# A change to a kernel

A Trainium2 kernel in Tile. Each change is traced through the code before it is run; then its result is given, and at the end why.

## The inputs

From the reference program:

~~~python
D_MODEL = 1024
BATCH = 1
SEQ = 256
DEPTH = 2
A_HEADS = 4
A_HEAD_DIM = 128
D_A = A_HEADS * A_HEAD_DIM
CHUNK = 128
B_GROUPS = 4
D_B = D_MODEL - D_A
B_CONV = 3
D_IN_AB = 2 * D_A + 3 * D_B
D_RNN = D_MODEL
LRU_HEADS = 8
LRU_HEAD_DIM = D_RNN // LRU_HEADS
C_CONV = 4
LRU_C = 8.0
N_GROUPS = 4
EXPERTS_PER_GROUP = 8
N_EXPERTS = N_GROUPS * EXPERTS_PER_GROUP
TOP_K = 2
D_EXPERT = 512
MOE_BLOCK = 128
N_EVEN = (DEPTH + 1) // 2
N_ODD = DEPTH // 2
EPS = 1e-6
POOL_WINDOWS = (2, 4, 8, 16)
POOL_GROUPS = len(POOL_WINDOWS)
POOL_GROUP_DIM = D_MODEL // 8
POOL_DIM = POOL_GROUPS * POOL_GROUP_DIM
POOL_WMAX = max(POOL_WINDOWS)
HEAD_DIM = 64
N_Q_HEADS = D_MODEL // 128
N_KV_HEADS = 2
GQA_GROUP = N_Q_HEADS // N_KV_HEADS
ATTN_DIM = N_Q_HEADS * HEAD_DIM
KV_DIM = N_KV_HEADS * HEAD_DIM
WINDOW = 128
BLOCK = 128
ROPE_THETA = 500000.0
ROT_DIM = HEAD_DIM // 4
N_BRANCHES = 2
IN_DIM = POOL_DIM + ATTN_DIM + 2 * KV_DIM + N_BRANCHES * D_MODEL
D_FF = 2816
def setup_inputs(seed=0):
    out = dict(first_inputs(seed))
    for name, value in second_inputs(seed + 1).items():
        if name != "x":
            out[name + "_2"] = value
    return out
def setup_inputs(seed=0):
    import zlib
    import numpy as np
    out = dict(_drawn_inputs(seed))
    spreads = {}
    factors = {'c_b_a': 8.0,
     'c_b_x': 5.849,
     'moe_b_rg': 4.089,
     'q_norm_2': 8.0,
     'k_norm_2': 8.0,
     'sinks_2': 46.118}
    for name, (base, spread) in spreads.items():
        noise = np.random.default_rng([zlib.crc32(name.encode()), seed]).standard_normal(out[name].shape)
        drawn = base * np.exp(spread * noise) if base else spread * noise
        out[name] = __import__('jax').numpy.asarray(drawn.astype(out[name].dtype))
    for name, factor in factors.items():
        out[name] = (out[name] * factor).astype(out[name].dtype)
    return out
~~~

## The kernel

This version passes the check below. Parts that the changes do not touch are left out, as marked.

~~~python
import math
from contextlib import ExitStack
from itertools import cycle
import numpy as np
import concourse.bass as bass
import concourse.tile as tile
from concourse import mybir
from concourse.bass import ds
from concourse._compat import with_exitstack
F32 = mybir.dt.float32
F32R = mybir.dt.float32r
BF16 = mybir.dt.bfloat16
I32 = mybir.dt.int32
AF = mybir.ActivationFunctionType
OP = mybir.AluOpType
AX = mybir.AxisListType
PSUM = bass.MemoryType.PSUM
D = 1024
T = 256
NB = T // 128
KT = D // 128
NE, NG, EPG = 32, 4, 8
CAP = 64
DE = 512
DFF = 2816
EPS = 1e-6
CH = 2048
NEG = -1.0e30
GELU_C = 0.044715
GELU_S = math.sqrt(2.0 / math.pi)
POOL_WINDOWS = (2, 4, 8, 16)
PADW = 16
SLOTS = {"ring": 5, "kx": 7, "ws": 3, "k8": 6, "s2": 5, "s1": 10}
LRU_ORDER = [(0, 0), (0, 1), (0, 2), (1, 0), (0, 3), (0, 4), (0, 5), (1, 1), (0, 6), (0, 7)] + [(1, j) for j in range(2, 8)]
COLS = {}
ROWS = {}
CONSTS = {}
def _lay(table, items):
    at = 0
    for name, n in items:
        table[name] = (at, n)
        at += n
    return at
N_COLS = _lay(COLS, [("mix0", 8), ("ffn0", 8), ("mix1", 8), ("ffn1", 8)]
              + [(f"{n}{l}", 8) for l in range(2) for n in ("f1_", "mx_", "f2_")]
              + [("a_ln", 4), ("bconv", 12), ("cconv", 32), ("cconvb", 8), ("cba", 8), ("cbx", 8),
                 ("clam", 8), ("pscale0", 4), ("pscale1", 4)])
N_ROWS = _lay(ROWS, [("rb0", 36), ("rb1", 36), ("qk0", 128), ("qk1", 128), ("sink0", 8), ("sink1", 8)])
N_CONSTS = _lay(CONSTS, [("ident", 128), ("mask", 256), ("iota", CAP), ("wg", 4), ("we", 32), ("cos", 16),
                         ("sin", 16), ("inv", 64), ("tri", 128), ("causal", 128)])
N_KEPT = CONSTS["tri"][0]
@with_exitstack
def build(ctx: ExitStack, tc: tile.TileContext, i, out, until=None):
    nc = tc.nc
    V, S, P, G = nc.vector, nc.scalar, nc.tensor, nc.gpsimd
    keep = ctx.enter_context(tc.tile_pool(name="keep", bufs=1))
    pool = ctx.enter_context(tc.tile_pool(name="pool", bufs=1))
    psum = ctx.enter_context(tc.tile_pool(name="psum", bufs=4, space=PSUM))
    ctx.enter_context(tc.manual_schedule())
    def k8(shape, name, dt=F32, tag="k8"):
        return pool.tile(shape, dt, name=name, tag=tag, bufs=SLOTS[tag])
    def s2(shape, name, dt=F32):
        return pool.tile(shape, dt, name=name, tag="s2", bufs=SLOTS["s2"])
    def s1(shape, name, dt=F32):
        return pool.tile(shape, dt, name=name, tag="s1", bufs=SLOTS["s1"])
    def tiny(shape, name, dt=F32, bufs=2):
        return pool.tile(shape, dt, name=name, bufs=bufs)
    def pair_k8(name, shape):
        return tuple(k8(shape, f"{name}{q}", F32R) for q in ("h", "l"))
    X = keep.tile([128, NB, D], F32, name="X")
    colt = keep.tile([128, N_COLS], F32, name="colt")
    cst = keep.tile([128, N_KEPT], F32, name="cst")
    rowt = keep.tile([128, N_ROWS], F32, name="rowt")
# ... lines 74 to 79 left out
    mhalf = keep.tile([128, 20], F32, name="mhalf")
    V.memset(mhalf, -0.5)
    warm = keep.tile([128, 1], F32, name="warm")
    S.activation(warm, mhalf[:, 0:1], AF.Tanh)
    def spread(t, ap, n):
        nc.sync.dma_start(t, bass.AP(tensor=ap.tensor, offset=ap.offset, ap=[[0, 128], [1, n]]))
    def col(name, j=None):
        a, w = COLS[name]
        return colt[:, a:a + w] if j is None else colt[:, a + j:a + j + 1]
    def row(name):
        a, w = ROWS[name]
        return rowt[:, a:a + w]
    def const(name):
        a, w = CONSTS[name]
        return cst[:, a:a + w]
    ident = const("ident")
    ones_b = keep.tile([128, 128], BF16, name="ones_b")
    V.memset(ones_b, 1.0)
    tri_b = keep.tile([128, 128], BF16, name="tri_b")
    def rsqrt(o, v):
        G.tensor_tensor(o, v, mhalf[:, :v.shape[-1]], OP.pow)
    class Stream:
        def __init__(self, ap, tags):
            self.ap, self.tags = ap, tags
            self.at, self.tiles = 0, []
        def ahead(self, n):
            while len(self.tiles) < min(n, self.ap.shape[0]):
                t = k8([128, CH], "wchunk", tag=next(self.tags))
                part = CH if self.tiles else CH // 2
                for c in range(0, CH, part):
                    nc.sync.dma_start(t[:, c:c + part], self.ap[len(self.tiles)][:, c:c + part])
                self.tiles.append(t)
        def units(self, width):
            c, a = divmod(self.at, CH)
            self.ahead(c + 1)
            self.at += width
            return self.tiles[c][:, a:a + width]
    class Pipe:
        def __init__(self):
            self.live, self.done = [], set()
        def add(self, gen):
            self.live.append(gen)
        def step(self):
            live, self.live = self.live, []
            self.live = [g for g in live if next(g, self) is not self] + self.live
        def until(self, *keys):
            while not self.done.issuperset(keys):
                self.step()
        def drain(self):
            while self.live:
                self.step()
            self.done.clear()
    pipe = Pipe()
    class Split:
        def __init__(self, stream):
            self.stream = stream
            self.left = (stream.ap.shape[0] * CH - stream.at) // 1024
            self.q = []
        def start(self, n):
            lo = []
            while len(self.q) < n and self.left:
                self.left -= 1
                w = self.stream.units(1024)
                g = k8([128, 2, 1024], "wsplit", F32R, tag="ws")
                S.activation(g[:, 0, :], w, AF.Copy)
                lo.append((g, w))
                self.q.append((g[:, 0, :], g[:, 1, :]))
            return lo
        def end(self, lo):
            for g, w in lo:
                V.tensor_tensor(g[:, 1, :], w, g[:, 0, :], OP.subtract)
        def fill(self, n):
            self.end(self.start(n))
        def __call__(self, held=0):
            if not self.q:
                self.fill(1)
            g = self.q.pop(0)
            lo = self.start(SLOTS["ws"] - 1 - held)
            pipe.step()
            self.end(lo)
            return g
    def bank(tag):
        return psum.tile([128, 512], F32, name=tag)
    def wst(o, w, x, nk, wcol=0):
        for k in range(nk):
            c = wcol + k * 128
            wh, wl = w[0][:, c:c + 128], w[1][:, c:c + 128]
            xh, xl = x[0][:, k, :], x[1][:, k, :]
            P.matmul(o, wh, xh, start=k == 0, stop=False)
            P.matmul(o, wh, xl, start=False, stop=False)
            P.matmul(o, wl, xh, start=False, stop=k == nk - 1)
    def tst(outs, b, x, k, w, wcols, first, last):
        sl = slice(b * 128, (b + 1) * 128)
        for n, (xi, wi) in enumerate(((0, 0), (0, 1), (1, 0))):
            for o, (c0, c1) in zip(outs, wcols):
                P.matmul(o, x[xi][:, k, sl], w[wi][:, c0:c1], start=first and n == 0, stop=last and n == 2)
    HALVES = ((0, 512), (512, 1024))
    def acc_banks():
        return [[bank("A") for _ in range(2)] for _ in range(NB)]
    class Update:
        def __init__(self, add=lambda b, h: None, late=lambda: None):
            self.add, self.late = add, late
    def acc_update(acc, scale, late):
        def add(b, h):
            xs = X[:, b, h * 512:(h + 1) * 512]
            V.scalar_tensor_tensor(xs, acc[b][h], scale, xs, OP.mult, OP.add)
        return Update(add, late)
    def split_evac(hi, lo, src, scale):
        S.activation(hi, src, AF.Copy, scale=scale)
        V.scalar_tensor_tensor(lo, src, scale, hi, OP.mult, OP.subtract)
    def split_sb(hi, lo, src):
        S.activation(hi, src, AF.Copy)
        V.tensor_tensor(lo, src, hi, OP.subtract)
    def squares(ss, b):
        for h in range(2):
            scr = s2([128, 512], "scr")
            S.activation(scr, X[:, b, h * 512:(h + 1) * 512], AF.Square, scale=D ** -0.5, accum_out=ss[:, h:h + 1])
    def inv_rms(r, ss):
        v = tiny([128, 1], "v")
        V.tensor_scalar(v, ss[:, 0:1], ss[:, 1:2], EPS, OP.add, OP.add)
        rsqrt(r, v)
    def transposed(b, h):
        p = bank("B")
        for k in range(4):
            P.transpose(p[:, k * 128:(k + 1) * 128], X[:, b, (4 * h + k) * 128:(4 * h + k + 1) * 128], ident)
        return p
    def normed(upd, gain, w):
        xt = pair_k8("xt", [128, KT, T])
        rs = tiny([128, NB], "rs")
        ss = tiny([128, NB, 2], "ssb")
        for b in range(NB):
            ps = []
            for h in range(2):
                upd.add(b, h)
                ps.append(transposed(b, h))
            if b == 0:
                upd.late()
            xs = [x[:, :, b * 128:(b + 1) * 128] for x in xt]
            ts = {}
            for n in range(5):
                if n < 4:
                    k = slice(2 * n, 2 * n + 2)
                    ts[n] = s1([128, 2, 128], "xs")
                    V.tensor_tensor(ts[n], ps[n // 2][:, (n % 2) * T:(n % 2 + 1) * T].rearrange("p (k t) -> p k t", k=2),
                                    col(gain)[:, k, None].to_broadcast([128, 2, 128]), OP.mult)
                    S.activation(xs[0][:, k, :], ts[n], AF.Copy)
                if n > 0:
                    k = slice(2 * n - 2, 2 * n)
                    V.tensor_tensor(xs[1][:, k, :], ts[n - 1], xs[0][:, k, :], OP.subtract)
            if b == 1:
                w.fill(2)
            squares(ss[:, b, :], b)
        for b in range(NB):
            inv_rms(rs[:, b:b + 1], ss[:, b, :])
        def over():
            p = bank("B")
            for b in range(NB):
                P.transpose(p[:, b * 128:(b + 1) * 128], rs[:, b:b + 1].to_broadcast([128, 128]), ident)
            r = s1([128, T], "rt")
            S.activation(r, p[:, :T], AF.Copy)
            return r
        return xt, rs, over
    def gelu2(x, n):
        t = (s2 if n > T else s1)([128, n], "gel")
        S.activation(t, x, AF.Square)
        yield
        V.scalar_tensor_tensor(t, t, 1.0 / GELU_C, x, OP.add, OP.mult)
        yield
        S.activation(t, t, AF.Tanh, scale=GELU_S * GELU_C)
        yield
        V.scalar_tensor_tensor(x, t, 1.0, x, OP.add, OP.mult)
    def out_tail(acc, y, gs, ks):
        def mm(n, b):
            tst(acc[b], b, *y(ks[n]), gs[n], HALVES, False, n == 1)
        for n, b in ((0, 0), (1, 0), (0, 1)):
            mm(n, b)
        return lambda: mm(1, 1)
    def out_product(y, w, nk, scale):
        acc = acc_banks()
        for k in range(nk - 2):
            g = w()
            pipe.until(("y", k))
            for b in range(NB):
                tst(acc[b], b, y, k, g, HALVES, k == 0, False)
        gs = [w(), w(1)]
        pipe.until(*[("y", k) for k in range(nk)])
        late = out_tail(acc, lambda k: (y, k), gs, (nk - 2, nk - 1))
        pipe.drain()
        return acc_update(acc, scale, late)
    def v_like(w, banks, xt, cols, per):
        for k in range(0, KT, per):
            g = w()
            for kk in range(per):
                for b in range(NB):
                    tst([banks[b]], b, xt, k + kk, g, ((kk * cols, (kk + 1) * cols),), k + kk == 0, k + kk == KT - 1)
    def mixer_ab(upd):
        st = Stream(i["w_ab"], RING1)
# ... lines 277 to 279 left out
        ws = s2([128, 4, 128], "ws")
# ... lines 281 to 310 left out
        def prepare():
            V.tensor_copy(tri_b, tri[:, 0, :])
            V.tensor_tensor(ws, ws, tri[:, 1:2, :].to_broadcast([128, 4, 128]), OP.mult)
            V.tensor_tensor(rr, rt, rt, OP.mult)
            yield
        def u_work(f, p):
            V.tensor_tensor(u[:, f, :], p[:, :T], rt, OP.mult)
            yield
            yield from gelu2(u[:, f, :], T)
        def gates_work(f, ps):
            gc = s1([128, T], "gc")
            cp = s1([128, T + 2], "cp")
# ... lines 323 to 336 left out
            for b in range(NB):
                P.matmul(q[:, b * 128:(b + 1) * 128], vn[:, b, f * 128:(f + 1) * 128], ws[:, f, :], start=True, stop=True)
            yield
            m = s1([128, T], "mx")
            V.scalar_tensor_tensor(m.rearrange("p (b t) -> p b t", b=NB), q[:, :T].rearrange("p (b t) -> p b t", b=NB),
                                   col("a_ln", f), wsb[:, f:f + 1, :].to_broadcast([128, NB, 128]), OP.mult, OP.add)
            V.scalar_tensor_tensor(m, u[:, f, :], 0.5, m, OP.mult, OP.mult)
            V.tensor_tensor(cv, cv, ps[2][:, :T], OP.mult)
            yield
            for n, src in enumerate((m, cv)):
# ... lines 347 to 356 left out
        for f in range(4):
            ps = []
            for n in range(3):
                p = bank("A" if n == 0 else "B")
                wst(p[:, :T], w(), xt, KT)
                ps.append(p)
                if n == 0:
                    pipe.add(gates_work(f, ps))
            if f == 2:
                pipe.add(lru_consts())
        return out_product(y, w, KT, 1.0)
    def log_sigmoid(ls):
        n = KT
        z, u, a = (tiny([128, n], f"ls{q}", bufs=1) for q in range(3))
        lam = col("clam")
        V.tensor_scalar(z, lam, -1.0, None, OP.mult)
        V.tensor_tensor(z, z, lam, OP.max)
        yield
        S.activation(u, z, AF.Exp, scale=-1.0)
        yield
        V.tensor_scalar(a, u, 2.0, None, OP.add)
# ... lines 378 to 388 left out
    def lru_consts():
        ls = tiny([128, KT], "ls", bufs=1)
        yield from log_sigmoid(ls)
        yield
        V.tensor_scalar(lru[0], ls, 4.0, None, OP.mult)
        V.tensor_scalar(lru[1], ls, -2.0, None, OP.mult)
        V.tensor_scalar(lru[2], col("cba"), 0.5, None, OP.mult)
        V.tensor_scalar(lru[3], col("cbx"), 0.5, None, OP.mult)
    lru = [keep.tile([128, KT], F32, name=f"lru{n}") for n in range(4)]
    def mixer_rglru(upd):
        ls4, lsm2, hba, hbx = lru
        st = Stream(i["w_c"], RING1)
        wax = st.units(CH)
        w = Split(st)
        w.fill(1)
        xt, rs, over = normed(upd, "mix1", w)
        aa, tt, gx, gt = (k8([128, KT, T], n) for n in ("aa", "tt", "gx", "gt"))
        def r_work(j, p):
            xp = s1([128, T + 3], "xp")
            G.memset(xp[:, 0:3], 0.0)
            V.tensor_tensor(xp[:, 3:], p[:, :T], rt, OP.mult)
            xr = s1([128, T], "xr")
            V.tensor_scalar(xr, xp[:, 0:T], col("cconv", j), col("cconvb", j), OP.mult, OP.add)
            for k in (1, 2, 3):
                V.scalar_tensor_tensor(xr, xp[:, k:k + T], col("cconv", 8 * k + j), xr, OP.mult, OP.add)
            yield
            q = bank("A")
            P.matmul(q[:, :T], wax[:, j * 256:j * 256 + 128], xr, start=True, stop=True)
            P.matmul(q[:, T:], wax[:, j * 256 + 128:j * 256 + 256], xr, start=True, stop=True)
            yield
            t, a, g = tt[:, j, :], aa[:, j, :], gx[:, j, :]
            S.activation(t, q[:, :T], AF.Tanh, scale=0.5, bias=hba[:, j:j + 1])
            S.activation(g, q[:, T:], AF.Tanh, scale=0.5, bias=hbx[:, j:j + 1])
            S.activation(a, t, AF.Exp, scale=ls4[:, j:j + 1], bias=ls4[:, j:j + 1])
            S.activation(t, t, AF.Tanh, scale=lsm2[:, j:j + 1], bias=lsm2[:, j:j + 1])
            yield
            V.scalar_tensor_tensor(g, g, 1.0, xr, OP.add, OP.mult)
            G.tensor_scalar(a, a, 1.0, None, OP.add)
            G.tensor_tensor(a, a, t, OP.mult)
            pipe.done.add(("r", j))
            d = s1([128, T], "d")
            G.tensor_scalar(d, a, -1.0, 2.0, OP.mult, OP.add)
            G.tensor_scalar(a, a, -1.0, 1.0, OP.mult, OP.add)
            G.tensor_tensor(g, g, d, OP.mult)
        def g_work(j, p):
            V.tensor_tensor(gt[:, j, :], p[:, :T], rt, OP.mult)
            yield
            yield from gelu2(gt[:, j, :], T)
            pipe.done.add(("g", j))
        def roots():
            while not pipe.done.issuperset(("r", j) for j in range(KT)):
                yield
            for h in range(2):
                S.activation(tt[:, 4 * h:4 * h + 4, :], tt[:, 4 * h:4 * h + 4, :], AF.Sqrt)
            for j in range(KT):
                pipe.add(y_work(j))
                if j % 2:
                    yield
# ... lines 447 to 460 left out
        for part, j in LRU_ORDER:
            p = bank("B")
            wst(p[:, :T], w(), xt, KT)
            if rt is None:
                rt = over()
            pipe.add((g_work if part else r_work)(j, p))
            if (part, j) == (0, KT - 1):
                pipe.add(roots())
        y = pair_k8("xt", [128, KT, T])
        pipe.done.add("y")
        return out_product(y, w, KT, 1.0)
    def moe(l, upd):
        st = Stream(i["w_moe"][l].rearrange("e c p n -> (e c) p n"), RING1)
        xT = k8([128, KT, T], "xT")
        wr = tiny([128, KT, 36], "wr", bufs=1)
        G.dma_start(wr, i["w_r"][l])
        x = pair_k8("x", [128, NB, D])
        Gt = tiny([128, NB, NE], "Gt", bufs=1)
        rk = tiny([128, NB, NE], "rk", bufs=1)
        rn = tiny([128, NB], "rn", bufs=1)
        mc = tiny([128, 1], "mc", I32, bufs=1)
        gain = f"ffn{l}"
        st.ahead(SLOTS["ring"] + SLOTS["kx"])
        gates = route(l, upd, x, xT, wr, Gt, rk, rn, mc)
        def between():
            gates()
            overflow(l, xT, gain, Gt, rk, rn, mc)
        return experts(st, x, gain, Gt, rk, between)
    def route(l, upd, x, xT, wr, Gt, rk, rn, mc):
        def sm(shape, name, dt=F32):
            return tiny(shape, name, dt, bufs=1)
        gain = col(f"ffn{l}")
        L = sm([128, NB, 36], "L")
        def x_lo(b):
            V.scalar_tensor_tensor(x[1][:, b, :], X[:, b, :], rn[:, b:b + 1], x[0][:, b, :], OP.mult, OP.subtract)
        bias = row(f"rb{l}")
        G.tensor_tensor(wr, wr, gain[:, :, None].to_broadcast([128, KT, 36]), OP.mult)
        for b in range(NB):
            sl = slice(b * 128, (b + 1) * 128)
            for h in range(2):
                upd.add(b, h)
                pr = transposed(b, h).rearrange("p (k t) -> p k t", k=4)
                if h:
                    V.tensor_copy(xT[:, 4:8, sl], pr)
                else:
                    S.activation(xT[:, 0:4, sl], pr, AF.Copy)
            if b == 0:
                upd.late()
            ss = tiny([128, 2], "ss")
            squares(ss, b)
            inv_rms(rn[:, b:b + 1], ss)
            p = bank("B")
            for k in range(KT):
                P.matmul(p[:, :36], xT[:, k, sl], wr[:, k, :], start=k == 0, stop=k == KT - 1)
            V.scalar_tensor_tensor(L[:, b, :], p[:, :36], rn[:, b:b + 1], bias, OP.mult, OP.add)
            S.activation(x[0][:, b, :], X[:, b, :], AF.Copy, scale=rn[:, b:b + 1])
            if b == 0:
                x_lo(b)
        def first_max(src, n, wname, m, oh, tmp, red):
            bc = [128, NB, n]
            V.tensor_reduce(m, src, AX.X, OP.max)
            V.tensor_tensor(tmp, src, m[:, :, None].to_broadcast(bc), OP.is_equal)
            V.tensor_tensor(tmp, tmp, const(wname)[:, None, :].to_broadcast(bc), OP.mult)
            V.tensor_reduce(red, tmp, AX.X, OP.max)
            V.tensor_tensor(oh, tmp, red[:, :, None].to_broadcast(bc), OP.is_equal)
        gl = L[:, :, 0:4]
        gm, red = sm([128, NB], "gm"), sm([128, NB], "red")
        ohg, tg = sm([128, NB, 4], "ohg"), sm([128, NB, 4], "tg")
        first_max(gl, 4, "wg", gm, ohg, tg, red)
        V.tensor_scalar(ohg, ohg, -NEG, NEG, OP.mult, OP.add)
        em = sm([128, NB, NE], "em")
        V.tensor_tensor(em.rearrange("p b (g e) -> p b g e", g=NG), L[:, :, 4:36].rearrange("p b (g e) -> p b g e", g=NG),
                        ohg[:, :, :, None].to_broadcast([128, NB, NG, EPG]), OP.add)
        m1, m2 = sm([128, NB], "m1"), sm([128, NB], "m2")
        o1, o2, te = sm([128, NB, NE], "o1"), sm([128, NB, NE], "o2"), sm([128, NB, NE], "te")
        first_max(em, NE, "we", m1, o1, te, red)
        V.scalar_tensor_tensor(em, o1, 4.0 * NEG, em, OP.mult, OP.add)
        first_max(em, NE, "we", m2, o2, te, red)
        A = sm([128, NB, NE], "Ab", BF16)
        V.tensor_tensor(A, o1, o2, OP.add)
        x_lo(1)
        p = bank("B")
        P.matmul(p[:, 0:NE], tri_b, A[:, 0, :], start=True, stop=True)
        P.matmul(p[:, NE:2 * NE], ones_b, A[:, 0, :], start=True, stop=False)
        P.matmul(p[:, NE:2 * NE], tri_b, A[:, 1, :], start=False, stop=True)
        P.matmul(p[:, 2 * NE:3 * NE], ones_b, A[:, 0, :], start=True, stop=False)
        P.matmul(p[:, 2 * NE:3 * NE], ones_b, A[:, 1, :], start=False, stop=True)
        pr = p[:, :2 * NE].rearrange("p (b e) -> p b e", b=NB)
        V.scalar_tensor_tensor(rk, pr, 1.0, A, OP.add, OP.mult)
        V.tensor_scalar(rk, rk, -1.0, None, OP.add)
        mx = sm([128, 1], "mxc")
        V.tensor_reduce(mx, p[:, 2 * NE:3 * NE], AX.X, OP.max)
        V.tensor_copy(mc, mx)
        return lambda: gates(L, gm, m1, m2, o1, o2, te, Gt, sm)
    def gates(L, gm, m1, m2, o1, o2, te, Gt, sm):
        eg = sm([128, NB, 4], "eg")
        V.tensor_tensor(eg, L[:, :, 0:4], gm[:, :, None].to_broadcast([128, NB, 4]), OP.subtract)
        S.activation(eg, eg, AF.Exp)
        gp = sm([128, NB], "gp")
        V.tensor_reduce(gp, eg, AX.X, OP.add)
        V.reciprocal(gp, gp)
        dl, th = sm([128, NB], "dl"), sm([128, NB], "thr")
        V.tensor_tensor(dl, m1, m2, OP.subtract)
        S.activation(th, dl, AF.Tanh, scale=0.5)
        hp, g1, g2 = sm([128, NB], "hp"), sm([128, NB], "g1"), sm([128, NB], "g2")
        V.tensor_scalar(hp, gp, 0.5, None, OP.mult)
        V.tensor_tensor(th, th, hp, OP.mult)
        V.tensor_tensor(g1, hp, th, OP.add)
        V.tensor_tensor(g2, hp, th, OP.subtract)
        bc = [128, NB, NE]
        V.tensor_tensor(Gt, o1, g1[:, :, None].to_broadcast(bc), OP.mult)
        V.tensor_tensor(te, o2, g2[:, :, None].to_broadcast(bc), OP.mult)
        V.tensor_tensor(Gt, Gt, te, OP.add)
    def experts(st, x, gain, Gt, rk, between):
        SG, XG, ST, GC, HT, DN = {}, {}, {}, {}, {}, {}
        NP = NE // 2
        def slots(g):
            s = s2([128, NB, 4, CAP], "slots", F32R)
            for b in range(NB):
                V.tensor_tensor(s[:, b], const("iota")[:, None, :].to_broadcast([128, 4, CAP]),
                                rk[:, b, 4 * g:4 * g + 4, None].to_broadcast([128, 4, CAP]), OP.is_equal)
            SG[g] = s.rearrange("p b e s -> p b (e s)")
            XG[g] = k8([128, KT, T], "xg")
        def gather(g, k0, k1, both=False):
            for k in range(k0, k1, 2):
                p = bank("B")
                for kk in range(2):
                    o = p[:, kk * T:(kk + 1) * T]
                    for h in range(2):
                        for b in range(NB):
                            P.matmul(o, x[h][:, b, (k + kk) * 128:(k + kk + 1) * 128], SG[g][:, b, :],
                                     start=b == 0 and h == 0, stop=b == 1 and h == 1)
                for kk in range(2):
                    src = p[:, kk * T:(kk + 1) * T]
                    if both and kk:
                        V.tensor_scalar(XG[g][:, k + kk, :], src, col(gain, k + kk), None, OP.mult)
                    else:
                        S.activation(XG[g][:, k + kk, :], src, AF.Copy, scale=col(gain, k + kk))
        def slots_T(n):
            g, c = n // 2, (n % 2) * 128
            p = bank("B")
            s = SG[g].bitcast(F32)
            for b in range(NB):
                P.transpose(p[:, b * 128:(b + 1) * 128], s[:, b, c:c + 128], ident)
            for j in range(2):
                for b in range(NB):
                    P.matmul(p[64 * j:64 * j + 64, T:T + 1], s[:, b, c + 64 * j:c + 64 * j + 64],
                             Gt[:, b, 2 * n + j:2 * n + j + 1], start=b == 0, stop=b == NB - 1)
            ST[n] = s1([128, T], "sT", F32R)
            S.activation(ST[n], p[:, :T], AF.Copy)
            GC[n] = tiny([128, 1], "gcol")
            V.tensor_scalar(GC[n], p[:, T:T + 1], 0.5, None, OP.mult)
        def gate_up(n):
            g, c = n // 2, (n % 2) * 128
            pg = [bank("A"), bank("A")]
            for k in range(KT):
                for j in range(2):
                    for h in range(2):
                        P.matmul(pg[h][64 * j:64 * j + 64, :], XG[g][:, k, c + 64 * j:c + 64 * j + 64],
                                 st.units(512), start=k == 0, stop=k == KT - 1)
            t = s2([128, DE], "th")
            S.activation(t, pg[0], AF.Tanh, scale=0.5)
            V.scalar_tensor_tensor(t, t, 1.0, pg[0], OP.add, OP.mult)
            V.tensor_tensor(t, t, pg[1], OP.mult)
            HT[n] = t
        def hid_T(n):
            p = bank("B")
            for k in range(4):
                P.transpose(p[:, k * 128:(k + 1) * 128], HT[n][:, k * 128:(k + 1) * 128], ident)
            hT = s2([128, 4, 128], "hT")
            S.activation(hT[:, 0:2], p[:, 0:256].rearrange("p (k s) -> p k s", k=2), AF.Copy)
            V.tensor_copy(hT[:, 2:4], p[:, 256:512].rearrange("p (k s) -> p k s", k=2))
            HT[n] = hT
        def down(n):
            hT = HT[n]
            pd = [bank("A"), bank("A")]
            for k in range(4):
                for j in range(2):
                    for h in range(2):
                        P.matmul(pd[h][64 * j:64 * j + 64, :], hT[:, k, 64 * j:64 * j + 64], st.units(512),
                                 start=k == 0, stop=k == 3)
            ye = k8([128, 2, D], "ye", F32R)
            y = (ye[:, 0, :], ye[:, 1, :])
            for h in range(2):
                sl = slice(h * 512, (h + 1) * 512)
                split_evac(y[0][:, sl], y[1][:, sl], pd[h], GC[n])
            DN[n] = y
        def scatter(n, tag="B"):
            y = DN[n]
            def add(b, h):
                p = bank(tag)
                sl = slice(h * 512, (h + 1) * 512)
                for q in range(2):
                    P.matmul(p, ST[n][:, b * 128:(b + 1) * 128], y[q][:, sl], start=q == 0, stop=q == 1)
                V.tensor_tensor(X[:, b, sl], X[:, b, sl], p, OP.add)
            return Update(add)
        slots(0)
        gather(0, 0, KT, both=True)
        between()
        for n in range(NP):
            gate_up(n)
            slots_T(n)
            if n:
                upd = scatter(n - 1)
                for b in range(NB):
                    for h in range(2):
                        upd.add(b, h)
            g = n // 2 + 1
            if 2 * g < NP and n % 2 == 0:
                slots(g)
            hid_T(n)
            if 2 * g < NP:
                gather(g, (n % 2) * 4, (n % 2) * 4 + 4)
            down(n)
        return scatter(NP - 1, "A")
    def overflow(l, xT, gain, Gt, rk, rn, mc):
        hT = k8([128, 4, T], "ohT", tag="ws")
        wt = k8([128, KT, 2, 128], "owt", tag="ws")
        wd = k8([128, 4, 512], "owd", tag="ws")
        gov = tiny([128, NB, NE], "gov", bufs=1)
        rr = s1([128, T], "orr")
        gc = tiny([128, NB], "ogc", bufs=1)
        t = s1([128, T], "ot")
        cnt = nc.values_load(mc[0:1, 0:1], min_val=0, max_val=T)
        w = i["w_moe"][l]
        with tc.If(cnt > CAP):
            V.scalar_tensor_tensor(gov, rk, float(CAP), Gt, OP.is_ge, OP.mult)
            pr = bank("B")
            for b in range(NB):
                P.transpose(pr[:, b * 128:(b + 1) * 128], rn[:, b:b + 1].to_broadcast([128, 128]), ident)
            V.tensor_copy(rr, pr[:, :T])
            for k in range(KT):
                V.scalar_tensor_tensor(xT[:, k, :], xT[:, k, :], col(gain, k), rr, OP.mult, OP.mult)
            with tc.For_i(0, NE // 2, 1) as e2:
                for j in range(2):
                    V.tensor_copy(gc, gov[:, :, ds(e2 * 2 + j, 1)].rearrange("p b e -> p (b e)"))
                    V.tensor_scalar(gc, gc, 0.5, None, OP.mult)
                    for f in range(4):
                        for k in range(KT):
                            nc.sync.dma_start(
                                wt[:, k], w[ds(e2, 1), k, :, j * 1024:(j + 1) * 1024]
                                .rearrange("o p (h n) -> p (o h) n", h=2)[:, :, f * 128:(f + 1) * 128])
                        p = bank("B")
                        for h in range(2):
                            for k in range(KT):
                                P.matmul(p[:, h * T:(h + 1) * T], wt[:, k, h, :], xT[:, k, :],
                                         start=k == 0, stop=k == KT - 1)
                        S.activation(t, p[:, :T], AF.Tanh, scale=0.5)
                        V.scalar_tensor_tensor(t, t, 1.0, p[:, :T], OP.add, OP.mult)
                        V.tensor_tensor(hT[:, f, :], t, p[:, T:], OP.mult)
                    for h in range(2):
                        for k in range(4):
                            nc.sync.dma_start(wd[:, k, :], w[ds(e2, 1), 8 + k, :, j * 1024 + h * 512:j * 1024 + (h + 1) * 512]
                                              .rearrange("o p n -> p (o n)"))
                        for b in range(NB):
                            p = bank("A")
                            for k in range(4):
                                P.matmul(p, hT[:, k, b * 128:(b + 1) * 128], wd[:, k, :], start=k == 0, stop=k == 3)
                            xs = X[:, b, h * 512:(h + 1) * 512]
                            V.scalar_tensor_tensor(xs, p, gc[:, b:b + 1], xs, OP.mult, OP.add)
    NF = DFF // 128
    def ffn(w, upd, gain):
        xt, rs, over = normed(upd, gain, w)
        acc = acc_banks()
        hs = {}
        def work(f, ps):
            t, th = s1([128, T], "ft"), s1([128, T], "fth")
            V.tensor_tensor(t, ps[0][:, :T], rt, OP.mult)
            yield
            S.activation(th, t, AF.Tanh, scale=0.5)
            yield
            V.scalar_tensor_tensor(t, th, 1.0, t, OP.add, OP.mult)
            V.tensor_tensor(t, t, ps[1][:, :T], OP.mult)
            V.tensor_tensor(t, t, rt, OP.mult)
            yield
            hs[f] = tuple(s1([128, 1, T], f"fh{q}", F32R) for q in ("h", "l"))
            S.activation(hs[f][0][:, 0, :], t, AF.Copy)
            yield
            V.tensor_tensor(hs[f][1][:, 0, :], t, hs[f][0][:, 0, :], OP.subtract)
            pipe.done.add(("h", f))
        for f in range(NF):
            ps = []
            for n in range(2):
                p = bank("B")
                wst(p[:, :T], w(), xt, KT)
                ps.append(p)
                if f == 0 and n == 0:
                    rt = over()
                if n == 0:
                    pipe.add(work(f, ps))
            if f >= 2:
                g = w()
# ... lines 753 to 756 left out
        pipe.until(("h", NF - 2), ("h", NF - 1))
        late = out_tail(acc, lambda f: (hs[f], 0), gs, (NF - 2, NF - 1))
        pipe.drain()
        return acc_update(acc, 0.25, late)
    def mix(w, upd, l):
# ... lines 762 to 768 left out
        rt = over()
        oTt = k8([128, 2, 4, T], "oT", F32R)
        oT = (oTt[:, 0], oTt[:, 1])
        pipe.add(attention(l, pq, pk, rs, oT))
        ub = [k8([128, 4, PADW + T], f"ub{n}", tag="kx") for n in range(3)]
        for n in range(3):
            G.memset(ub[n][:, :, :PADW], 0.0)
        pyt = k8([128, 2, 4, T], "py", F32R)
        py = (pyt[:, 0], pyt[:, 1])
        tg = [k8([128, KT, T], f"tg{n}", tag="kx") for n in range(2)]
        def up_work(f, p):
            V.tensor_tensor(ub[0][:, f, PADW:], p[:, :T], rt, OP.mult)
# ... lines 781 to 794 left out
        def gate_work(f, p):
            t = tg[f // KT][:, f % KT, :]
            V.tensor_tensor(t, p[:, :T], rt, OP.mult)
            yield
            S.activation(t, t, AF.Tanh, scale=0.5)
            pipe.done.add(("t", f))
# ... lines 801 to 805 left out
        def branch_work(n, f, p):
            t = tg[n][:, f, :]
            V.scalar_tensor_tensor(t, t, 1.0, p, OP.add, OP.mult)
            yield
            if n:
                V.tensor_tensor(t, t, tg[0][:, f, :], OP.add)
                split_sb(m[0][:, f, :], m[1][:, f, :], t)
                pipe.done.add(("y", f))
# ... lines 814 to 826 left out
        def shift_add(o, s, g0, sh):
            G.tensor_tensor(o[:, g0:, full], s[:, g0:, full], s[:, g0:, PADW - sh:PADW - sh + T], OP.add)
# ... lines 829 to 842 left out
    def attention(l, pq, pk, rs, oT):
        NH = 10
# ... lines 845 to 853 left out
        ss = tiny([128, NB * NH], "qss", bufs=1)
# ... lines 855 to 857 left out
        S.activation(sf, qf, AF.Square, scale=0.125)
# ... lines 859 to 914 left out
        for b in range(NB):
# ... lines 916 to 924 left out
            for h in range(8):
                S.activation(scs[b][:, h, :], scs[b][:, h, :], AF.Exp, bias=nm[:, h:h + 1], accum_out=den[:, h:h + 1])
                if h % per == per - 1:
                    yield
# ... lines 929 to 939 left out
        for b in range(NB):
            for kb in range(b + 1):
                t = k8([128, 8, 128], "pT", tag="kx")
                ps = [bank("A"), bank("A")]
                for h4 in range(2):
                    for n in range(4):
                        P.transpose(ps[h4][:, n * 128:(n + 1) * 128], scs[b][:, 4 * h4 + n, kb * 128:(kb + 1) * 128], ident)
                yield
                for h4 in range(2):
                    S.activation(t[:, 4 * h4:4 * h4 + 4, :], ps[h4].rearrange("p (n t) -> p n t", n=4), AF.Copy)
                pT[b, kb] = t
            if b == 0:
                continue
            yield
        for b in range(NB):
# ... lines 955 to 960 left out
            yield
            sl = slice(b * 128, (b + 1) * 128)
            split_sb(oT[0][:, :, sl], oT[1][:, :, sl], p.rearrange("p (n t) -> p n t", n=4))
        pipe.done.add("oT")
    def final_norm(upd):
        gr = k8([128, D], "gr")
        fg = i["fin_g"]
        G.dma_start(gr, bass.AP(tensor=fg.tensor, offset=fg.offset, ap=[[0, 128], [1, D]]))
        def add(b, h):
            if h == 0:
                r = tiny([128, 1], "fr")
                for n in range(2):
                    upd.add(b, n)
                ss = tiny([128, 2], "ss")
                squares(ss, b)
                inv_rms(r, ss)
                add.r = r
            xs = X[:, b, h * 512:(h + 1) * 512]
            V.scalar_tensor_tensor(xs, xs, add.r, gr[:, h * 512:(h + 1) * 512], OP.mult, OP.mult)
        return Update(add, upd.late)
    def finish(upd):
        for b in range(NB):
            for h in range(2):
                upd.add(b, h)
                sl = slice(h * 512, (h + 1) * 512)
                nc.sync.dma_start(out[0, b * 128:(b + 1) * 128, sl], X[:, b, sl])
            if b == 0:
                upd.late()
    RING1, RING2 = cycle(["ring"] * SLOTS["ring"] + ["kx"] * SLOTS["kx"]), cycle(["ring"])
    upd = Update()
    for l in range(2):
        upd = mixer_rglru(upd) if l else mixer_ab(upd)
        if until == f"mixer{l}":
            return finish(upd)
        upd = moe(l, upd)
        if until == f"moe{l}":
            return finish(upd)
    w = Split(Stream(i["w_2"], RING2))
    w.stream.ahead(SLOTS["ring"])
    w.fill(2)
    upd = final_norm(upd)
    if until == "block1":
        return finish(upd)
    for l in range(2):
        for part in ("ffn1", "mix", "ffn2"):
            upd = mix(w, upd, l) if part == "mix" else ffn(w, upd, f"f{part[-1]}_{l}")
            if until == f"{part}{l}":
                return finish(upd)
    finish(upd)
def _c(a):
    return np.ascontiguousarray(a)
def _colv(v):
    return v.reshape(-1, 128).T
def _ftiles(w, k=KT):
    f = w.shape[1] // 128
    return w.reshape(k, 128, f, 128).transpose(1, 2, 0, 3).reshape(128, f, k * 128)
def _krows(w):
    k = w.shape[0] // 128
    return w.reshape(k, 128, -1).transpose(1, 0, 2).reshape(128, -1)
def _chunks(a):
    return _c(a.reshape(128, -1, CH).transpose(1, 0, 2))
def _consts():
    c = np.zeros((128, N_CONSTS), np.float32)
    def put(name, v):
        a, n = CONSTS[name]
        c[:, a:a + n] = v
# ... lines 1027 to 1038 left out
    ang = np.arange(T, dtype=np.float32)[:, None] * inv[None]
    put("cos", np.cos(ang).astype(np.float32).reshape(NB, 128, 8).transpose(1, 0, 2).reshape(128, 16))
    put("sin", np.sin(ang).astype(np.float32).reshape(NB, 128, 8).transpose(1, 0, 2).reshape(128, 16))
    t = np.arange(PADW)
    put("inv", np.concatenate([1.0 / np.minimum(t + 1, w) for w in POOL_WINDOWS])[None])
    return c
def _pack(x, norm_mix_g, norm_ffn_g, norm_final_g, ab_w_in, a_ln_g, a_ws, a_ws_b, b_conv_w, ab_w_out,
          c_w_in, c_conv_w, c_conv_b, c_w_a, c_b_a, c_w_x, c_b_x, c_lambda, c_w_out, moe_w_rg,
          moe_b_rg, moe_w_re, moe_b_re, moe_w_gate, moe_w_up, moe_w_down, ln_ffn1_2, w_ffn1_gu_2,
          w_ffn1_down_2, ln_mix_2, w_in_2, pool_w_2, pool_scale_2, w_pool_branch_2, q_norm_2,
# ... lines 1049 to 1051 left out
    def put(name, v, at=0):
        a = COLS[name][0] + at
        c[:, a:a + v.shape[1]] = v
# ... lines 1055 to 1071 left out
    r["consts"] = _consts()
    r["rows"] = np.concatenate(
        [np.concatenate([moe_b_rg[l], moe_b_re[l]]) for l in range(2)]
        + [np.concatenate([q_norm_2[l], k_norm_2[l]]) for l in range(2)] + [sinks_2[l] for l in range(2)])[None]
    r["wsb"] = _c(a_ws_b[0].reshape(1, -1))
    r["fin_g"] = _c(norm_final_g[None])
    r["ws"] = _c(a_ws[0].transpose(2, 0, 1))
    w = ab_w_in[0]
    u, v, gb, gc, xb = (w[:, n * 512:(n + 1) * 512] for n in range(5))
    cx = np.stack([_ftiles(gc), _ftiles(xb), _ftiles(gb)], axis=2)
    r["w_ab"] = _chunks(np.concatenate([_krows(v), _ftiles(u).reshape(128, -1), cx.reshape(128, -1),
                                        _krows(ab_w_out[0].reshape(2, 4, 128, D).transpose(1, 0, 2, 3).reshape(D, D))], axis=1))
    wi = _ftiles(c_w_in[0])
    wi = np.stack([wi[:, j if part else KT + j] for part, j in LRU_ORDER], axis=1)
    ax = np.stack([c_w_a[0], c_w_x[0]], axis=1).transpose(2, 0, 1, 3).reshape(128, -1)
    r["w_c"] = _chunks(np.concatenate([ax, wi.reshape(128, -1), _krows(c_w_out[0])], axis=1))
    r["w_r"] = _c(np.concatenate([moe_w_rg, moe_w_re], axis=2).reshape(2, KT, 128, 36).transpose(0, 2, 1, 3))
    m = np.empty((2, NE // 2, 12, 128, 2, 2, 512), np.float32)
    m[:, :, :8, :, :, 0] = moe_w_gate.reshape(2, 16, 2, 8, 128, 512).transpose(0, 1, 3, 4, 2, 5)
    m[:, :, :8, :, :, 1] = moe_w_up.reshape(2, 16, 2, 8, 128, 512).transpose(0, 1, 3, 4, 2, 5)
    m[:, :, 8:] = moe_w_down.reshape(2, 16, 2, 4, 128, 2, 512).transpose(0, 1, 3, 4, 2, 5, 6)
    r["w_moe"] = m.reshape(2, NE // 2, 12, 128, CH)
    def ffn_w(gu, dn):
        nf = DFF // 128
        g, uu = _ftiles(gu[:, :DFF]), _ftiles(gu[:, DFF:])
        d = dn.reshape(nf, 128, D).transpose(1, 0, 2)
        parts = []
        for f in range(nf):
            parts += [g[:, f], uu[:, f]]
            if f >= 2:
                parts.append(d[:, f - 2])
        return np.concatenate(parts + [d[:, f] for f in range(nf - 2, nf)], axis=1)
    heads = np.array([0, 4, 1, 5, 2, 6, 3, 7])
    seq = []
    for l in range(2):
        w = w_in_2[l]
        up, q, kv, gl = w[:, :512], w[:, 512:1024], w[:, 1024:1280], w[:, 1280:]
        q = q.reshape(D, 8, 64)[:, heads].reshape(D, 512)
        wa = w_attn_branch_2[l].reshape(8, 64, D)[heads].reshape(512, D)
        br = np.stack([_ftiles(w_pool_branch_2[l], 4), _ftiles(wa, 4)], axis=1)
        seq.append(ffn_w(w_ffn1_gu_2[l], w_ffn1_down_2[l]))
        seq.append(np.concatenate([_krows(q), _krows(kv), _ftiles(up).reshape(128, -1), _ftiles(gl).reshape(128, -1),
                                   br.reshape(128, -1), _krows(w_out_2[l])], axis=1))
        seq.append(ffn_w(w_ffn2_gu_2[l], w_ffn2_down_2[l]))
    r["w_2"] = _chunks(np.concatenate(seq, axis=1))
    r["pool_w"] = _c(pool_w_2.transpose(0, 2, 1, 3))
    return r
def kernel(**inputs):
# ... lines 1120 to 1124 left out
    for n, a in arrays.items():
        feeds[f"in_{n}_dram"] = a
        aps[n] = nc.dram_tensor(f"in_{n}_dram", a.shape, F32, kind="ExternalInput").ap()
    o = nc.dram_tensor("out_0_dram", (1, T, D), F32, kind="ExternalOutput").ap()
# ... lines 1129 to 1133 left out
~~~

## The check

Each version is built for the chip and then run in the instruction-level simulator with its race detector on. The run must end, and the outputs must be finite and agree with the reference within bounds. A version can fail by a data race, a semaphore race, a deadlock, NaN or inf, wrong values, a read of memory that it has not written, or a refusal by the build. The simulator fills memory that was never written with NaN and refuses most reads of bytes that still belong to an earlier tile. Tile gives a tile its slot at its first write; tiles of one tag take their slots in the order in which the code first writes them, while other ready work may be reordered; a deadlock over slots is found when the kernel is built.

## Change 1, to the kernel above

~~~diff
--- before.py
+++ after.py
@@ -30,6 +30,7 @@
 GELU_S = math.sqrt(2.0 / math.pi)
 POOL_WINDOWS = (2, 4, 8, 16)
 PADW = 16
+RING_MOE = 15
 SLOTS = {"ring": 5, "kx": 7, "ws": 3, "k8": 6, "s2": 5, "s1": 10}
 LRU_ORDER = [(0, 0), (0, 1), (0, 2), (1, 0), (0, 3), (0, 4), (0, 5), (1, 1), (0, 6), (0, 7)] + [(1, j) for j in range(2, 8)]
 COLS = {}
@@ -398,9 +399,10 @@
     def mixer_rglru(upd):
         ls4, lsm2, hba, hbx = lru
         st = Stream(i["w_c"], RING1)
-        wax = st.units(CH)
+        st.ahead(1)
+        wax = Stream(i["w_ax"], RING1).units(CH)
+        st.ahead(SLOTS["ring"])
         w = Split(st)
-        w.fill(1)
         xt, rs, over = normed(upd, "mix1", w)
         aa, tt, gx, gt = (k8([128, KT, T], n) for n in ("aa", "tt", "gx", "gt"))
         def r_work(j, p):
@@ -422,10 +424,10 @@
             S.activation(a, t, AF.Exp, scale=ls4[:, j:j + 1], bias=ls4[:, j:j + 1])
             S.activation(t, t, AF.Tanh, scale=lsm2[:, j:j + 1], bias=lsm2[:, j:j + 1])
             yield
-            V.scalar_tensor_tensor(g, g, 1.0, xr, OP.add, OP.mult)
-            G.tensor_scalar(a, a, 1.0, None, OP.add)
-            G.tensor_tensor(a, a, t, OP.mult)
+            V.scalar_tensor_tensor(a, a, 1.0, t, OP.add, OP.mult)
             pipe.done.add(("r", j))
+            G.tensor_scalar(g, g, 1.0, None, OP.add)
+            G.tensor_tensor(g, g, xr, OP.mult)
             d = s1([128, T], "d")
             G.tensor_scalar(d, a, -1.0, 2.0, OP.mult, OP.add)
             G.tensor_scalar(a, a, -1.0, 1.0, OP.mult, OP.add)
@@ -470,7 +472,7 @@
         pipe.done.add("y")
         return out_product(y, w, KT, 1.0)
     def moe(l, upd):
-        st = Stream(i["w_moe"][l].rearrange("e c p n -> (e c) p n"), RING1)
+        st = Stream(i["w_moe"][l].rearrange("e c p n -> (e c) p n"), cycle(["ring"] * SLOTS["ring"] + ["kx"] * SLOTS["kx"] + ["ws"] * SLOTS["ws"]))
         xT = k8([128, KT, T], "xT")
         wr = tiny([128, KT, 36], "wr", bufs=1)
         G.dma_start(wr, i["w_r"][l])
@@ -481,41 +483,41 @@
         mc = tiny([128, 1], "mc", I32, bufs=1)
         gain = f"ffn{l}"
         st.ahead(SLOTS["ring"] + SLOTS["kx"])
-        gates = route(l, upd, x, xT, wr, Gt, rk, rn, mc)
-        def between():
-            gates()
-            overflow(l, xT, gain, Gt, rk, rn, mc)
-        return experts(st, x, gain, Gt, rk, between)
-    def route(l, upd, x, xT, wr, Gt, rk, rn, mc):
+        gates = route(l, st, upd, x, xT, wr, Gt, rk, rn, mc)
+        return experts(st, x, gain, Gt, rk, gates, lambda: overflow(l, xT, gain, Gt, rk, rn, mc))
+    def route(l, st, upd, x, xT, wr, Gt, rk, rn, mc):
         def sm(shape, name, dt=F32):
             return tiny(shape, name, dt, bufs=1)
         gain = col(f"ffn{l}")
         L = sm([128, NB, 36], "L")
-        def x_lo(b):
-            V.scalar_tensor_tensor(x[1][:, b, :], X[:, b, :], rn[:, b:b + 1], x[0][:, b, :], OP.mult, OP.subtract)
         bias = row(f"rb{l}")
+        t = k8([128, NB, D], "t")
+        ss = tiny([128, NB, 2], "ssb")
+        lg = []
         G.tensor_tensor(wr, wr, gain[:, :, None].to_broadcast([128, KT, 36]), OP.mult)
         for b in range(NB):
             sl = slice(b * 128, (b + 1) * 128)
+            ps = []
             for h in range(2):
                 upd.add(b, h)
-                pr = transposed(b, h).rearrange("p (k t) -> p k t", k=4)
-                if h:
-                    V.tensor_copy(xT[:, 4:8, sl], pr)
-                else:
-                    S.activation(xT[:, 0:4, sl], pr, AF.Copy)
+                ps.append(transposed(b, h).rearrange("p (k t) -> p k t", k=4))
+            S.activation(xT[:, 0:4, sl], ps[0], AF.Copy)
+            V.tensor_copy(xT[:, 4:8, sl], ps[1])
             if b == 0:
                 upd.late()
-            ss = tiny([128, 2], "ss")
-            squares(ss, b)
-            inv_rms(rn[:, b:b + 1], ss)
+                st.ahead(RING_MOE)
+            squares(ss[:, b, :], b)
             p = bank("B")
+            lg.append(p)
             for k in range(KT):
                 P.matmul(p[:, :36], xT[:, k, sl], wr[:, k, :], start=k == 0, stop=k == KT - 1)
-            V.scalar_tensor_tensor(L[:, b, :], p[:, :36], rn[:, b:b + 1], bias, OP.mult, OP.add)
+        for b in range(NB):
+            inv_rms(rn[:, b:b + 1], ss[:, b, :])
+        for b in range(NB):
+            V.scalar_tensor_tensor(L[:, b, :], lg[b][:, :36], rn[:, b:b + 1], bias, OP.mult, OP.add)
             S.activation(x[0][:, b, :], X[:, b, :], AF.Copy, scale=rn[:, b:b + 1])
-            if b == 0:
-                x_lo(b)
+            S.activation(t[:, b, :], X[:, b, :], AF.Copy, scale=rn[:, b:b + 1])
+            G.tensor_tensor(x[1][:, b, :], t[:, b, :], x[0][:, b, :], OP.subtract)
         def first_max(src, n, wname, m, oh, tmp, red):
             bc = [128, NB, n]
             V.tensor_reduce(m, src, AX.X, OP.max)
@@ -538,7 +540,6 @@
         first_max(em, NE, "we", m2, o2, te, red)
         A = sm([128, NB, NE], "Ab", BF16)
         V.tensor_tensor(A, o1, o2, OP.add)
-        x_lo(1)
         p = bank("B")
         P.matmul(p[:, 0:NE], tri_b, A[:, 0, :], start=True, stop=True)
         P.matmul(p[:, NE:2 * NE], ones_b, A[:, 0, :], start=True, stop=False)
@@ -571,7 +572,7 @@
         V.tensor_tensor(Gt, o1, g1[:, :, None].to_broadcast(bc), OP.mult)
         V.tensor_tensor(te, o2, g2[:, :, None].to_broadcast(bc), OP.mult)
         V.tensor_tensor(Gt, Gt, te, OP.add)
-    def experts(st, x, gain, Gt, rk, between):
+    def experts(st, x, gain, Gt, rk, gates, overflow):
         SG, XG, ST, GC, HT, DN = {}, {}, {}, {}, {}, {}
         NP = NE // 2
         def slots(g):
@@ -618,6 +619,9 @@
                     for h in range(2):
                         P.matmul(pg[h][64 * j:64 * j + 64, :], XG[g][:, k, c + 64 * j:c + 64 * j + 64],
                                  st.units(512), start=k == 0, stop=k == KT - 1)
+            if n == 0:
+                st.ahead(RING_MOE + KT)
+                overflow()
             t = s2([128, DE], "th")
             S.activation(t, pg[0], AF.Tanh, scale=0.5)
             V.scalar_tensor_tensor(t, t, 1.0, pg[0], OP.add, OP.mult)
@@ -656,7 +660,7 @@
             return Update(add)
         slots(0)
         gather(0, 0, KT, both=True)
-        between()
+        gates()
         for n in range(NP):
             gate_up(n)
             slots_T(n)
@@ -674,9 +678,10 @@
             down(n)
         return scatter(NP - 1, "A")
     def overflow(l, xT, gain, Gt, rk, rn, mc):
-        hT = k8([128, 4, T], "ohT", tag="ws")
-        wt = k8([128, KT, 2, 128], "owt", tag="ws")
-        wd = k8([128, 4, 512], "owd", tag="ws")
+        hT = k8([128, 4, T], "ohT")
+        wo = k8([128, CH], "ow")
+        wt = wo.rearrange("p (k h n) -> p k h n", k=KT, h=2)
+        wd = wo.rearrange("p (k n) -> p k n", k=4)
         gov = tiny([128, NB, NE], "gov", bufs=1)
         rr = s1([128, T], "orr")
         gc = tiny([128, NB], "ogc", bufs=1)
@@ -713,7 +718,7 @@
                             nc.sync.dma_start(wd[:, k, :], w[ds(e2, 1), 8 + k, :, j * 1024 + h * 512:j * 1024 + (h + 1) * 512]
                                               .rearrange("o p n -> p (o n)"))
                         for b in range(NB):
-                            p = bank("A")
+                            p = bank("B")
                             for k in range(4):
                                 P.matmul(p, hT[:, k, b * 128:(b + 1) * 128], wd[:, k, :], start=k == 0, stop=k == 3)
                             xs = X[:, b, h * 512:(h + 1) * 512]
@@ -986,7 +991,8 @@
                 nc.sync.dma_start(out[0, b * 128:(b + 1) * 128, sl], X[:, b, sl])
             if b == 0:
                 upd.late()
-    RING1, RING2 = cycle(["ring"] * SLOTS["ring"] + ["kx"] * SLOTS["kx"]), cycle(["ring"])
+    RING1 = cycle(["ring"] * SLOTS["ring"] + ["kx"] * SLOTS["kx"])
+    RING2 = cycle(["ring"])
     upd = Update()
     for l in range(2):
         upd = mixer_rglru(upd) if l else mixer_ab(upd)
@@ -1084,7 +1090,8 @@
     wi = _ftiles(c_w_in[0])
     wi = np.stack([wi[:, j if part else KT + j] for part, j in LRU_ORDER], axis=1)
     ax = np.stack([c_w_a[0], c_w_x[0]], axis=1).transpose(2, 0, 1, 3).reshape(128, -1)
-    r["w_c"] = _chunks(np.concatenate([ax, wi.reshape(128, -1), _krows(c_w_out[0])], axis=1))
+    r["w_ax"] = _chunks(ax)
+    r["w_c"] = _chunks(np.concatenate([wi.reshape(128, -1), _krows(c_w_out[0])], axis=1))
     r["w_r"] = _c(np.concatenate([moe_w_rg, moe_w_re], axis=2).reshape(2, KT, 128, 36).transpose(0, 2, 1, 3))
     m = np.empty((2, NE // 2, 12, 128, 2, 2, 512), np.float32)
     m[:, :, :8, :, :, 0] = moe_w_gate.reshape(2, 16, 2, 8, 128, 512).transpose(0, 1, 3, 4, 2, 5)
~~~

### Trace

1. Hunks in order.
- `RING_MOE = 15`: new constant.
- `mixer_rglru` head: `wax` gets its own stream `w_ax`; `st.ahead(1)` and `st.ahead(5)` are added, `w.fill(1)` goes. Tags ring, kx, ws.
- `r_work`: `(a+1)*t` moves to VectorE, `(g+1)*xr` to GpSimd. Tags k8 and s1.
- `moe`: a fresh tag cycle of 5 ring, 7 kx, 3 ws; `gates` and `overflow` are passed separately.
- `route`: new k8 tile `t`, `ss` under tag ssb, logit banks kept in `lg` (PSUM B), `st.ahead(15)`, `x[1]` written by GpSimd; `x_lo` goes.
- `experts`: `st.ahead(23)` and `overflow()` move into `gate_up(0)`; `gates()` stays after the first gather.
- `overflow`: `hT` and `wo` on k8, `wt` and `wd` as views of `wo`, down bank A becomes B.
- `RING1`/`RING2`: one line split in two.
- `_pack`: `ax` leaves `w_c` and becomes `w_ax`.

2. Stream counts in `mixer_rglru`. `ax` is 2048 columns, so `_chunks` gives one chunk. `w_c` is 16·1024 + 8·1024 = 24576 columns, 12 chunks. With `st.at` at 0, `left` = 24, against 16 calls in the `LRU_ORDER` loop and 8 in `out_product`. `for n, a in arrays.items()` declares the new input; the rest of `kernel` is left out.

3. Do ring and kx suffice there? `w_ab` is 4096 + 4096 + 12288 + 8192 = 28672 columns, 14 chunks, so `RING1` stands at 2, and `moe` no longer draws from it. Chunk 0, `wax` and chunk 1 take positions 2, 3, 4 (ring), chunks 2–8 take kx, chunks 9–11 ring. That is six ring tiles on five slots; chunk 11 takes the slot of chunk 0 or 1, split long before. The previous `moe` reads its last chunks, 188–191, in `down(15)`, earlier in program order. The removed `w.fill(1)` only started one split early: `if b == 1: w.fill(2)` in `normed` fills the queue before the first `w()`.

4. `r_work` values. `scalar_tensor_tensor(a, a, 1.0, t, add, mult)` is the old pair of GpSimd lines, and the two new GpSimd lines are the old VectorE line. Could `roots` overwrite `t` with its Sqrt too early? The read of `t` is traced on the line above `pipe.done.add(("r", j))`, so Tile has the read before the write. `xr` is last read before `d` is first written, so the s1 peak is unchanged. All operands are fp32 SBUF tiles starting at partition 0. `y_work` is left out.

5. PSUM B in `route`. For b = 0: `ps[0]`, `ps[1]`, `lg[0]`. For b = 1: a fourth bank, then a fifth and sixth, which reuse the first two, already emptied by the `xT` copies. Only `lg[0]` is held across. The incoming `upd` comes from `acc_update` and holds the four A banks, none of B. ScalarE reads `ps[0]` and VectorE `ps[1]`, two live tiles and so two banks.

6. Read-before-write in `route`. `squares(ss[:, b, :], b)` writes both columns for each b before either `inv_rms`. `rn` is complete before the third loop. `upd.late()` still precedes `upd.add(1, h)`. `x[0][:, b]` and `t[:, b]` are written on the two lines above the subtraction. `t − x[0]` is the fp32 product minus its rounded part, the quantity that `x_lo` formed.

7. The subtraction is `G.tensor_tensor(x[1][:, b, :], t[:, b, :], x[0][:, b, :], OP.subtract)`. All three operands are in SBUF, which GpSimd can reach. Output and second input are float32r, and no other printed GpSimd line has a float32r operand. The Trainium skill does not say whether GpSimd may write float32r. This point stays open as a possible refusal by the build.

8. ws slots. `st.ahead(12)` takes 5 ring and 7 kx. Chunks 12–14 need all three ws slots, of which `gs = [w(), w(1)]` holds two; the last reader is `mm(1, 1)` inside `late`. `st.ahead(RING_MOE)` stands directly after `upd.late()`, so the loads wait on an earlier matmul that needs nothing from them. A chunk is 2048·4 = 8 KiB, equal to the `[128, 2, 1024]` split tile, so the tag does not grow.

9. The loads before the `If`. `gate_up(0)` reads 4·512 columns per k, chunks 0–7. `st.ahead(23)` writes 15–19 (ring, freed by 0–4) and 20–22 (kx, freed by 5–7). Live at the `If`: kx 8–11 and 20–22 = 7, ws 12–14 = 3, ring 15–19 = 5. Every slot is full, none is exceeded, and a 24th chunk would have waited on a reader behind the `If`. `overflow` no longer asks for ws. A middle trip, n = 7, reads 84–95, and each chunk c waits on c − 15 at worst. The last: 192 = 12·15 + 12, so 177–179 are the final ws chunks, read in `down(14)` before the next `Split` writes ws.

10. k8 at the `If`, six slots. First writes: `xT`, `x[0]`, `t`, `x[1]`, `XG[0]`, then `wo` and `hT`, seven tiles. Does the seventh block? `t` is last read by the subtraction of step 7, before `slots(0)`. Across the `If` live `xT`, the `x` pair and `XG[0]`; with `wo` and `hT` that is exactly 6. The mixer's `y` pair is last read in `late`. Afterwards `xT`, `wo` and `hT` are free, and the `x` pair, two `xg` and `ye` fit. Parts of `mixer_ab` are left out; no printed use of its tiles follows `late`.

11. PSUM across the `If`. `pg` holds two A banks, written with `stop` at k = 7 and read after the block. The block uses only B (`pr`, the gate/up bank, the down bank), each read before the fourth allocation after it. No B tile is live on entry: the count bank is read by `tensor_reduce(mx, ...)` in `route`, and the four banks of the first gather by their evacuations into `XG[0]`. No matmul in the block can touch the banks of `pg`.

12. The aliasing in `wo`. With `moe_b_rg` scaled by 4.089 one expert may exceed 64 tokens, so the block is traced as running. `wt` is 8·2·128 and `wd` 4·512, both 2048 columns. For each f all eight `wt[:, k]` are loaded before the matmuls. After f = 3, `wd` overwrites them, for h = 0 and h = 1, all four k each time. At j = 1, f = 0 reloads the whole of `wt`. No view is read with the other's data, both are one tile whose access history Tile tracks, and the back edge is a barrier.

13. Moved reads. `gates()` writes `Gt` before `overflow` and `slots_T(0)`. `overflow` scales `xT` in place and adds to `X`; the later gathers read the `x` pair, and `scatter` adds to `X` after the block.

14. Weighing. No fault certain on any schedule was found. The slot counts of steps 9 and 10 fit with nothing to spare. The riskiest new access is the first write into `wo`, which needs the sixth k8 slot and then alternates two views; it is closed by `G.tensor_tensor(x[1][:, b, :], t[:, b, :], ...)` being the last read of `t`, and by the full reload in `for k in range(KT): nc.sync.dma_start(wt[:, k], ...)`. The float32r output on GpSimd ranks first among the possible faults, a slot deadlock from a tile in unprinted lines second. The version is expected to pass.

Verdict before the run: it passes the check (chance of passing: 72 in 100).

### Result

The version passed the check.

## Why change 1 passed

A near version deadlocked:

~~~text
DeadlockException: Deadlock detected!
Tile A_1452 (needed by I-1308, BassTileConditionalBlock from kernel.py::690) is waiting for a slot of tag 'A' (without tag= or offset=, a tile's tag is its name) of pool 'psum' (bufs=4); only 2 of that tag's slots are held (by A_1238, A_1239), but this control-flow block can't start until as many are free as its body uses.
If the tiles on a line above must be live at the same time, raise bufs= for their tag or give some of them another tag.
  line 1135, in kernel: with tile.TileContext(nc) as tc:
~~~

From that version to this one:

~~~diff
--- before.py
+++ after.py
@@ -483,8 +483,8 @@
         mc = tiny([128, 1], "mc", I32, bufs=1)
         gain = f"ffn{l}"
-        st.ahead(RING_MOE)
-        gates = route(l, upd, x, xT, wr, Gt, rk, rn, mc)
+        st.ahead(SLOTS["ring"] + SLOTS["kx"])
+        gates = route(l, st, upd, x, xT, wr, Gt, rk, rn, mc)
         return experts(st, x, gain, Gt, rk, gates, lambda: overflow(l, xT, gain, Gt, rk, rn, mc))
-    def route(l, upd, x, xT, wr, Gt, rk, rn, mc):
+    def route(l, st, upd, x, xT, wr, Gt, rk, rn, mc):
         def sm(shape, name, dt=F32):
             return tiny(shape, name, dt, bufs=1)
@@ -506,4 +506,5 @@
             if b == 0:
                 upd.late()
+                st.ahead(RING_MOE)
             squares(ss[:, b, :], b)
             p = bank("B")
@@ -718,5 +719,5 @@
                                               .rearrange("o p n -> p (o n)"))
                         for b in range(NB):
-                            p = bank("A")
+                            p = bank("B")
                             for k in range(4):
                                 P.matmul(p, hT[:, k, b * 128:(b + 1) * 128], wd[:, k, :], start=k == 0, stop=k == 3)
~~~

The change could most easily have broken where `overflow()` now stands: inside `gate_up(0)`, after the matmuls into `pg = [bank("A"), bank("A")]` and before `S.activation(t, pg[0], AF.Tanh, scale=0.5)`. Two of the four A slots stay held across the `If`, and their readers come after the block.

The deciding rule comes from the message: a control-flow block cannot start until as many slots of a tag are free as its body uses, where, as with `A` here, the body's own tiles hold none yet. In the near version the down product in `overflow` still took `p = bank("A")`, traced 2·2·2 = 8 times in the body (j, h, b). The two holders `A_1238` and `A_1239` are likely `pg[0]` and `pg[1]`; they are freed only behind the block, so `A_1452` waited for ever.

The line `p = bank("B")` in the down loop removes every A tile from the body, and no B tile has a reader behind the block. The kernel before the change also had `bank("A")` there. It was protected by `between()`, which ran `overflow` before the first `gate_up`, when no A bank had a reader behind the block.

The pass is a simulator result; the chip was not run.

The trace in hindsight. The forecast was right. Step 11 decided it: `pg` holds two A banks across the `If` and the body takes only B. The rule that a block needs its slots free at entry went unstated, and step 14 ranked `wo` above this place. Step 7 holds: no other printed GpSimd line shows a float32r operand; the doubt it raised is settled for build and simulator only. Step 3 holds too: chunks 9 and 10 fill the two ring slots that chunk 0, `wax` and chunk 1 leave, so chunk 11 takes the slot of chunk 0 or 1, as written. Steps 2, 4 and 10 rested on left-out lines.

To carry over. When a `tc.If` block is moved to a point where tiles are written before it and read after it, list per tag the slots held across the block, and check that the body's tiles of that tag do not need them.
